# A change to a kernel

A Trainium2 kernel in Tile. Each change is traced through the code before it is run; then its result is given, and at the end why.

## The inputs

From the reference program:

~~~python
D_MODEL = 1024
BATCH = 1
SEQ = 512
DEPTH = 1
CTX_LEN = 256
GRID_W = 64
GLA_HEADS = 4
GLA_DK = 128
GLA_DV = 256
GLA_RANK = 16
GLA_TAU = 16.0
GLA_CHUNK = 64
GLA_QK = GLA_HEADS * GLA_DK
GLA_V = GLA_HEADS * GLA_DV
RET_HEADS = 4
RET_DK = 128
RET_DV = 256
RET_CHUNK = 128
RET_QK = RET_HEADS * RET_DK
RET_V = RET_HEADS * RET_DV
ROPE_BASE = 10000.0
N_GROUPS = 4
EXPERTS_PER_GROUP = 8
N_EXPERTS = N_GROUPS * EXPERTS_PER_GROUP
TOP_K = 2
EXPERT_FF = 256
MOE_BLOCK = 128
NORM_EPS = 1e-6
IN_SPLITS = (GLA_QK, GLA_QK, GLA_V, GLA_V, GLA_RANK, GLA_RANK,
             RET_QK, RET_QK, RET_V, RET_V, D_MODEL, D_MODEL)
IN_WIDTH = sum(IN_SPLITS)
kernel_name = 'hybrid_gla_retention_hmoe_dit_block'
_drawn_inputs = setup_inputs
def setup_inputs(seed: int = 0) -> dict:
    key = jax.random.key(seed)
    ks = jax.random.split(key, 24)
    def nrm(k, shape, scale):
        return jax.random.normal(k, shape, jnp.float32) * scale
    D = D_MODEL
    return {
        'x': nrm(ks[0], (BATCH, SEQ, D), 1.0),
        'c': nrm(ks[1], (BATCH, D), 1.0),
        'ctx': nrm(ks[2], (BATCH, CTX_LEN, D), 1.0),
        'c_ctx': nrm(ks[3], (D,), 1.0),
        'w_ada': nrm(ks[4], (DEPTH, D, 6 * D), D ** -0.5),
        'b_ada': nrm(ks[5], (DEPTH, 6 * D), 0.02),
        'norm_mix': 1.0 + nrm(ks[6], (DEPTH, D), 0.05),
        'norm_ffn': 1.0 + nrm(ks[7], (DEPTH, D), 0.05),
        'w_in': nrm(ks[8], (DEPTH, D, IN_WIDTH), D ** -0.5),
        'gla_lr_w': nrm(ks[9], (DEPTH, 2, GLA_RANK, GLA_QK), GLA_RANK ** -0.5),
        'gla_lr_b': nrm(ks[10], (DEPTH, 2, GLA_QK), 0.1),
        'gla_norm': 1.0 + nrm(ks[11], (DEPTH, GLA_DV), 0.05),
        'w_branch_gla': nrm(ks[12], (DEPTH, GLA_V, D), GLA_V ** -0.5),
        'w_branch_ret': nrm(ks[13], (DEPTH, RET_V, D), RET_V ** -0.5),
        'w_out': nrm(ks[14], (DEPTH, D, D), D ** -0.5),
        'w_router_group': nrm(ks[15], (DEPTH, D, N_GROUPS), D ** -0.5),
        'b_router_group': nrm(ks[16], (DEPTH, N_GROUPS), 0.01),
        'w_router_expert': nrm(ks[17], (DEPTH, D, N_EXPERTS), D ** -0.5),
        'b_router_expert': nrm(ks[18], (DEPTH, N_EXPERTS), 0.01),
        'w_expert_gate': nrm(ks[19], (DEPTH, N_EXPERTS, D, EXPERT_FF), D ** -0.5),
        'w_expert_up': nrm(ks[20], (DEPTH, N_EXPERTS, D, EXPERT_FF), D ** -0.5),
        'w_expert_down': nrm(ks[21], (DEPTH, N_EXPERTS, EXPERT_FF, D), EXPERT_FF ** -0.5),
        'norm_final': 1.0 + nrm(ks[22], (D,), 0.05),
    }
def setup_inputs(seed=0):
    import zlib
    import numpy as np
    out = dict(_drawn_inputs(seed))
    spreads = {}
    factors = {'b_router_group': 5.789, 'b_router_expert': 2.854, 'gla_lr_b': 2.741}
    for name, (base, spread) in spreads.items():
        noise = np.random.default_rng([zlib.crc32(name.encode()), seed]).standard_normal(out[name].shape)
        drawn = base * np.exp(spread * noise) if base else spread * noise
        out[name] = __import__('jax').numpy.asarray(drawn.astype(out[name].dtype))
    for name, factor in factors.items():
        out[name] = (out[name] * factor).astype(out[name].dtype)
    return out
~~~

## The kernel

This version passes the check below. Parts that the changes do not touch are left out, as marked.

~~~python
import math
from contextlib import ExitStack, nullcontext
from functools import partial
import numpy as np
import concourse.bass as bass
import concourse.tile as tile
from concourse import mybir
from concourse._compat import with_exitstack
F32 = mybir.dt.float32
F32R = mybir.dt.float32r
I32 = mybir.dt.int32
U8 = mybir.dt.uint8
U32 = mybir.dt.uint32
AF = mybir.ActivationFunctionType
OP = mybir.AluOpType
PSUM = bass.MemoryType.PSUM
D = 1024
T = 512
TC = 256
NK = 8
H = 4
DK = 128
DV = 256
EPS = 1e-6
# ... lines 25 to 30 stand in the diff
V_C, V_CC, V_NM, V_BA, V_GN, V_LB, V_N, V_N1 = 0, 8, 16, 24, 72, 74, 82, 72
K_ID, K_DM, K_QF, K_QB, K_KD, K_CO, K_SI, K_TR, K_N = 0, 128, 640, 1152, 1664, 1688, 2200, 2712, 2840
# ... lines 33 to 44 stand in the diff
LC = 3
# ... lines 46 to 51 stand in the diff
    k[:, K_ID:K_ID + 128] = np.eye(128)
    hh = np.arange(H, dtype=np.float64)
    lf, lb = np.log1p(-2.0 ** (-5.0 - hh)), np.log1p(-2.0 ** (-5.5 - hh))
    s, t = p[:, None].astype(np.float64), p[None, :].astype(np.float64)
# ... lines 56 to 66 left out
    for i, pos in enumerate((tt // 64, tt % 64)):
# ... lines 68 to 84 left out
def kernel_body(ctx: ExitStack, tc: tile.TileContext, io, dbg=None):
    nc = tc.nc
    dbg = dbg or {}
    sb = ctx.enter_context(tc.tile_pool(name="sb", bufs=1))
    ps = ctx.enter_context(tc.tile_pool(name="ps", bufs=1, space=PSUM))
    dram = ctx.enter_context(tc.tile_pool(name="dram", bufs=1, space=bass.MemoryType.DRAM))
    st_x, st_w = ExitStack(), ExitStack()
    px = st_x.enter_context(tc.tile_pool(name="px", bufs=1, side="right", reuse_waits="tile"))
    pw = st_w.enter_context(tc.tile_pool(name="pw", bufs=1, reuse_waits="tile"))
    def t4(shape, name, dt=F32):
        return sb.tile(shape, dt, name=name, tag="s4", bufs=N4)
    def t2(shape, name, dt=F32):
        return pw.tile(shape, dt, name=name, tag="s2", bufs=N2)
    def t1(shape, name, dt=F32):
        return pw.tile(shape, dt, name=name, tag="s1", bufs=N1)
    def small(n, name, bufs=4):
        return sb.tile([128, n], F32, name=name, bufs=bufs)
    def pj(shape=(128, 512)):
        return ps.tile(list(shape), F32, name="pj", bufs=4)
    def sc(shape=(128, 512)):
        return ps.tile(list(shape), F32, name="sc", bufs=4)
    def rsqrt(var, n, name, eng, half=False, plus=None):
        v, y, a = small(n, name + "v"), small(n, name + "y"), small(n, name + "a")
        if plus is None:
            nc.vector.tensor_scalar(v, var, EPS, None, op0=OP.add)
        else:
            nc.vector.scalar_tensor_tensor(v, var, EPS, plus, op0=OP.add, op1=OP.add)
        nc.vector.tensor_scalar(y.bitcast(I32), v.bitcast(I32), -0.5, float(0x5f3759df), op0=OP.mult, op1=OP.add)
        eng.tensor_scalar(v, v, -0.5, None, op0=OP.mult)
        for _ in range(3):
            if n == 1 and eng is nc.vector:
                eng.scalar_tensor_tensor(a, y, y, v, op0=OP.mult, op1=OP.mult)
            else:
                eng.tensor_mul(a, y, y)
                eng.tensor_mul(a, a, v)
            if eng is nc.vector:
                eng.scalar_tensor_tensor(y, a, 1.5, y, op0=OP.add, op1=OP.mult)
            else:
                eng.tensor_scalar(a, a, 1.5, None, op0=OP.add)
                eng.tensor_mul(y, y, a)
# ... lines 125 to 130 stand in the diff
    vT = sb.tile([128, V_N], F32, name="vT")
    def vectors(parts, a, b):
        vecs = t1([b - a, 128], "vecs")
        for name, at, n, q in parts:
            src = io[name]
            q.dma_start(vecs[at - a:at - a + n], bass.AP(tensor=src.tensor, offset=src.offset, ap=[[128, n], [1, 128]]))
        vp = sc()
        nc.tensor.transpose(vp[:, :b - a], vecs, ident[:b - a, :b - a])
        nc.vector.tensor_copy(vT[:, a:b], vp[:, :b - a])
    xin = [t4([128, D], f"xin{i}") for i in range(6)]
    def load_x(r):
        for i in r:
            src = io["x"][0, 128 * i:128 * (i + 1)] if i < 4 else io["ctx"][0, 128 * (i - 4):128 * (i - 3)]
# ... lines 144 to 177 left out
    last = {}
# ... lines 179 to 193 left out
    nc.vector.tensor_scalar(bsc, vT[:, V_BA + 8:V_BA + 16], 1.0, None, op0=OP.add)
    squares_in(range(2, 6))
    for a, b in ((0, 4), (4, 6)):
        va = small(b - a, f"xva{a}")
        nc.vector.tensor_scalar(va, ss[:, a:b], 1.0 / D, None, op0=OP.mult)
        rs = rsqrt(va, b - a, f"xr{a}", nc.vector)
        for i in range(a, b):
            nc.vector.tensor_scalar(xin[i], xin[i], rs[:, i - a:i - a + 1], None, op0=OP.mult)
    xt = {}
    mus = {}
    def modulation(j):
        pr = sc()
        for k, w in enumerate(ada_t.pop(j)):
            for n in range(2):
                nc.tensor.matmul(pr[:4, :256], scR[:, k].rearrange("p x a -> p (x a)"), w[n],
                                 start=(k == 0 and n == 0), stop=(k == NK - 1 and n == 1), skip_group_check=True)
        row = sb.tile([4, 256], F32, name="adarow", bufs=2)
        with nullcontext() if j else tc.issue_after(last["sq"].ins):
            (nc.vector.tensor_copy if j else nc.scalar.copy)(row, pr[:4, :256])
        pm = pr[:, 256:260].rearrange("p (a b) -> p a b", a=2)
        for a in range(2):
            nc.tensor.matmul(pm[:, a], row[:, 128 * a:128 * a + 128], sel, start=(a == 0), stop=True,
                             skip_group_check=True)
        mu = small(4, "mu", 3).rearrange("p (a b) -> p a b", a=2)
        nc.vector.tensor_scalar(mu[:, 0], pm[:, 0], vT[:, V_BA + j:V_BA + j + 1], None, op0=OP.add)
        nc.vector.tensor_scalar(mu[:, 1], pm[:, 1], bsc[:, j:j + 1], vT[:, V_NM + j:V_NM + j + 1],
                                op0=OP.add, op1=OP.mult)
        mus[j] = mu
    def modulated(j, b):
# ... lines 223 to 229 left out
        pt = sc((128, n * 128))
# ... lines 231 to 237 left out
    items = []
# ... lines 239 to 250 left out
    def mm_feat(accs, w, a, first, ks=range(4)):
# ... lines 252 to 262 left out
    def tok_block(src, col, X, with_ctx, done):
        st = {}
# ... lines 265 to 276 left out
    def feat_block(src, col, X, with_ctx, done):
        st = {}
# ... lines 279 to 292 left out
    gens = []
    B = {}
    def gates(pr):
        held, last = [], None
        for h in (2 * pr, 2 * pr + 1):
            bl, bc, ac = [], t2([128, 2, TC], "bc"), t2([128, 2, TC], "ac")
            for d in range(2):
                pl, pc = sc(), sc((128, TC))
                for w in (w2h, w2l):
                    lw = w[:, d, 128 * h:128 * (h + 1)]
                    nc.tensor.matmul(pl, lw, lrT[:, :T], start=(w is w2h), stop=(w is w2l))
                    nc.tensor.matmul(pc, lw, lrT[:, T:], start=(w is w2h), stop=(w is w2l))
                bias = vT[:, V_LB + 4 * d + h:V_LB + 4 * d + h + 1]
                bl.append(t2([128, T], "bl"))
                for p, n, dst, a in ((pl, T, bl[d], t2([128, T], "al")), (pc, TC, bc[:, d], ac[:, d])):
                    nc.vector.tensor_scalar(dst, p, bias, 0.0, op0=OP.add, op1=OP.min)
                    nc.scalar.activation(a, p, AF.Abs, bias=bias)
                    last = nc.scalar.activation(a, a, AF.Exp, scale=-1.0)
                    held.append((d, n, dst, a))
                yield
            B[h] = bl, bc
        for d, n, dst, a in held:
            with tc.issue_after(last.ins):
                nc.scalar.activation(a, a, AF.Ln, bias=1.0)
            nc.gpsimd.tensor_sub(dst, dst, a)
            if d == 0:
                nc.vector.tensor_tensor_scan(dst, smask[:, :n], dst, 0.0, OP.mult, OP.add)
            else:
                nc.vector.tensor_tensor_scan(dst[:, ::-1], smask[:, :n], dst[:, ::-1], 0.0, OP.mult, OP.add)
            yield
# ... lines 323 to 329 left out
    def gla_head(h):
# ... lines 331 to 337 left out
        for i in range(4):
            nc.scalar.activation(e[:, i], bc.rearrange("p d (c t) -> p (d c) t", t=128)[:, i], AF.Exp,
                                 scale=-1.0 / TAU, bias=tt[:, i:i + 1])
        e2 = e.rearrange("p (d c) t -> p d (c t)", d=2)
        nc.vector.tensor_mul(e2, e2, KC[h][:, None, :].to_broadcast([128, 2, TC]))
        pt = sc((128, 4, 128))
# ... lines 344 to 363 left out
        for d in range(2):
            e = t2([128, 3, 128], "ke")
            for i in range(3):
                c = i + d
                nc.scalar.activation(e[:, i], bl[d][:, 128 * c:128 * (c + 1)], AF.Exp,
                                     scale=-1.0 / TAU, bias=tl[:, 4 * d + c:4 * d + c + 1])
            nc.vector.tensor_mul(e, e, KK[h].rearrange("p (c t) -> p c t", t=128)[:, d:d + 3])
            pt = sc((128, 3, 128))
# ... lines 372 to 426 left out
        po = [sc((128, 2, 256)) for _ in range(2)]
# ... lines 428 to 437 left out
        rs = rsqrt(s2, 4, "gr", nc.gpsimd, half=True)
# ... lines 439 to 445 left out
    def ret_head(h):
# ... lines 447 to 496 left out
        po = [sc((128, 2, 256)) for _ in range(2)]
# ... lines 498 to 507 left out
        rs = rsqrt(mv[:, :, 1], 4, "rr", nc.gpsimd, half=True)
# ... lines 509 to 580 left out
    ada_b = [t4([128, D], f"adab{g}") for g in range(4)]
    def late_ada():
# ... lines 583 to 610 left out
        nc.sync.dma_start(nfb, bass.AP(tensor=io["norm_ffn"].tensor, offset=io["norm_ffn"].offset, ap=[[0, 128], [1, D]]))
        nc.vector.scalar_tensor_tensor(ada_b[2], ada_b[2], 1.0, nfb, op0=OP.add, op1=OP.mult)
# ... lines 613 to 631 left out
    hres = [None] * 4
# ... lines 633 to 654 left out
    def merge(br, j):
        def done(p0, p1):
            for f, p in enumerate((p0, p1)):
# ... lines 658 to 662 left out
                else:
                    nc.gpsimd.tensor_add(g, g, Y1.pop(i))
                    yh[i], yl[i] = (py[0].tile([128, T], F32R, name=f"y{a}{i}") for a in "hl")
                    nc.scalar.copy(yh[i], g)
# ... lines 667 to 675 left out
            return oT[8 * self.br + k][:, self.part]
    for br, (cm, wb) in enumerate(((C_MG, "w_branch_gla"), (C_MR, "w_branch_ret"))):
        for j in range(4):
            feat_block(w_in, cm + 256 * j, XL, False, keep_m(j))
# ... lines 680 to 686 stand in the diff
    nc.gpsimd.memset(rb[:, 4:8], -3.0e38)
    def iota(shape, name, pattern, base=0, mult=0):
        t = sb.tile(shape, F32, name=name)
        nc.gpsimd.iota(t, pattern=pattern, base=base, channel_multiplier=mult, allow_small_or_imprecise_dtypes=True)
        return t
    iot = iota([128, 128], "iot", [[1, 128]])
    tok1 = iota([128, 4, 1], "tok1", [[128, 4], [0, 1]], mult=1)
    blk = iota([128, 9], "blk", [[128, 9]])
    oh = sb.tile([128, 4, 2, 32], F32, name="oh")
    wk = sb.tile([128, 4, 2], F32, name="wk")
    pre = sb.tile([128, 4, 32], F32, name="pre")
# ... lines 698 to 702 left out
    os_ = sb.tile([128, 4, 32], F32, name="os")
# ... lines 704 to 706 left out
    SS, CN = {}, []
# ... lines 708 to 711 left out
    def squares(i, n, w):
        if n == 0:
            SS[i] = small(2, "hss", 4)
        nc.scalar.activation(w, hres[i][:, 512 * n:512 * (n + 1)], AF.Square, scale=1.0 / 32.0,
                             accum_out=SS[i][:, n:n + 1])
    def route_rows(i):
        r, ss, xf = hres[i], SS.pop(i), t4([128, D], "xf")
        hT = t4([128, NK, 128], "hT")
        pl = sc((128, 40))
        for b in range(2):
            pt = sc((128, 4, 128))
# ... lines 723 to 729 left out
        rs = rsqrt(ss[:, 0:1], 1, "xfr", nc.vector, plus=ss[:, 1:2])
# ... lines 731 to 738 left out
        nc.vector.scalar_tensor_tensor(l, pl, rs, rb, op0=OP.mult, op1=OP.add)
# ... lines 740 to 757 left out
    def gate_weights():
        ge, gw, e2, z = (sb.tile([128, 4] + sh, F32, name=n) for n, sh in (("ge", [4]), ("gw", []), ("e2", []), ("z", [])))
        nc.vector.tensor_sub(ge, lg[:, :, 0:4], mg[:, :, 0:1].to_broadcast([128, 4, 4]))
        nc.scalar.activation(ge, ge, AF.Exp)
        nc.vector.tensor_sub(e2, me[:, :, 1], me[:, :, 0])
        nc.scalar.activation(e2, e2, AF.Exp)
        nc.vector.tensor_reduce(gw, ge, axis=AX, op=OP.add)
        nc.vector.scalar_tensor_tensor(z, e2, 1.0, gw, op0=OP.add, op1=OP.mult)
        nc.vector.reciprocal(wk[:, :, 0], z)
        nc.vector.tensor_mul(wk[:, :, 1], wk[:, :, 0], e2)
# ... lines 768 to 779 left out
    def out_tiles(j, a, w):
# ... lines 781 to 783 left out
        for i in range(4):
# ... lines 785 to 792 left out
            add_rows(i, slice(512, 1024), p, w[:, 0])
# ... lines 794 to 796 left out
    n_wo = len(items)
    for j in range(2):
        out_stream(j)
    for j in range(2, 4):
        for a in range(2):
            items.append((wsrc(io["w_out"][0], 512 * a, 512 * a + 512, 256 * j, 256 * j + 256), partial(out_tiles, j, a)))
# ... lines 803 to 809 stand in the diff
        cn = CN[0]
        nc.vector.tensor_tensor_scan(starts[:, 1:], ones[:, :32], cn[:, 4], 0.0, OP.mult, OP.add)
        a, b = t4([128, 4, 32], "sta"), t4([128, 4, 2, 32], "stb")
        nc.vector.tensor_add(a, cn[:, 0:4], starts[:, None, 0:32].to_broadcast([128, 4, 32]))
        nc.vector.tensor_mul(b, a[:, :, None, :].to_broadcast([128, 4, 2, 32]), oh)
        nc.vector.tensor_reduce(cpos, b, axis=AX, op=OP.add)
        cp = cpos.rearrange("p i k -> p (i k)")
        ge = sb.tile([128, 8, 9], F32, name="cge")
        nc.vector.tensor_tensor(ge, cp[:, :, None].to_broadcast([128, 8, 9]), blk[:, None, :].to_broadcast([128, 8, 9]),
# ... lines 819 to 821 left out
        nc.vector.tensor_reduce(sm, ge[:, :, 1:9], axis=AX, op=OP.add)
        nc.gpsimd.tensor_sub(oj, ge[:, :, 0:8], ge[:, :, 1:9])
        nc.vector.scalar_tensor_tensor(sm, sm, -128.0, cp, op0=OP.mult, op1=OP.add)
        nc.gpsimd.tensor_mul(oj.rearrange("p (i k) j -> p i k j", k=2), oj.rearrange("p (i k) j -> p i k j", k=2),
                             tok1[:, :, :, None].to_broadcast([128, 4, 2, 8]))
        tab = sc((128, 8))
        P = t4([128, 8, 128], "P", F32R)
        for m in range(8):
            nc.vector.tensor_scalar(P[:, m], iot, sm[:, m:m + 1], None, op0=OP.is_equal)
            nc.tensor.matmul(tab, P[:, m], oj[:, m], start=(m == 0), stop=(m == 7))
        last["tok"] = nc.vector.tensor_copy(tokI, tab)
        nc.gpsimd.memset(XS[0][:, :, 1024:], 0.0)
        for j in range(8):
            fetch(j)
        nc.scalar.copy(ctl[:, 0:32], starts[0:1, 0:32])
        nc.scalar.copy(ctl[:, 32:64], cn[0:1, 4])
        nc.scalar.copy(pre, cn[:, 0:4])
# ... lines 839 to 845 stand in the diff
    bno = sb.tile([128, 1], F32, name="bno")
    nc.gpsimd.memset(bno, 0.0)
    pcol = iota([128, 1], "pcol", [[0, 1]], mult=1)
    rowI = sb.tile([128, 8], I32, name="rowI")
    def result_rows():
        t = tot.rearrange("p (a g) -> p g a", g=4)
        y = yst.rearrange("p (a g) -> p g a", g=4)
        w = y4()
        inc, tp = (w[:, a:a + 32].rearrange("p (g a) -> p g a", g=4) for a in (0, 32))
        pos = w[:, 64:192].rearrange("p (i e) -> p i e", i=4)
        row = w[:, 192:448].rearrange("p (i k e) -> p i k e", i=4, k=2)
        nc.vector.tensor_copy(tp, t)
        nc.vector.tensor_tensor_scan(inc.rearrange("p g a -> p (g a)"), ones[:, :32], tp.rearrange("p g a -> p (g a)"),
                                     0.0, OP.mult, OP.add)
# ... lines 860 to 881 stand in the diff
                                OP.is_gt)
        nc.vector.tensor_tensor_scan(cum, ones[:, :96], fl.rearrange("p l e -> p (l e)"), 0.0, OP.mult, OP.add)
        n = sb.tile([1, 1], I32, name="extra")
        nc.vector.tensor_copy(n, cum[0:1, 95:96])
        return nc.values_load(n, min_val=0, max_val=7)
    EX = {}
    def sorted_block(j):
        if j == 0:
            EX[0] = {"x": xk(0)}
        for b in range(2):
            p = sc((128, 4, 128))
            for k in range(4):
                kk = 4 * b + k
                nc.tensor.transpose(p[:, k], XG[j][:, 128 * kk:128 * (kk + 1)], ident)
            o = XS[0][:, 4 * b:4 * b + 4, 128 * j:128 * (j + 1)]
            if j == 0:
                h, l = EX[0]["x"]
                bs = slice(4 * b, 4 * b + 4)
                last[ACT] = nc.scalar.copy(h[:, bs], p)
                last[DVE] = nc.vector.tensor_sub(l[:, bs], p, h[:, bs])
            with after(ACT), after(DVE):
                if b or j == 0:
                    last["xs"] = nc.vector.tensor_copy(o, p)
                else:
                    nc.scalar.copy(o, p)
    IOff = bass.IndirectOffsetOnAxis
    def gather(buf, idx, rows, src=None):
        return nc.gpsimd.indirect_dma_start(out=buf, out_offset=None, in_=xf_d if src is None else src,
                                            in_offset=IOff(ap=idx, axis=0), bounds_check=rows - 1, oob_is_err=False)
    ACT, DVE, STE, SP = (getattr(mybir.EngineType, n) for n in ("Activation", "DVE", "Pool", "SP"))
    STQ = nc.gpsimd
    PM = []
    def after(eng):
        return tc.issue_after(last[eng].ins) if eng in last else nullcontext()
    RING = {}
    def ring(kind, n, size, make):
        r = RING.setdefault(kind, {})
        if n % size not in r:
            r[n % size] = make()
        return r[n % size]
    def m1k(name, n, dt=F32):
        return ring(name, n, 2, lambda: PM[0].tile([128, 256], dt, name=name, tag="m1", bufs=6))
    def y4(dt=F32):
        return PM[0].tile([128, D], dt, name="y", tag="y", bufs=4)
    def xe(e, dt=F32R):
        return PM[0].tile([128, D], dt, name="xe", tag=f"xe{e % 2}", bufs=2)
    def xk(e):
        return tuple(xe(e).rearrange("p (k t) -> p k t", t=128) for _ in range(2))
    def take(e):
        with after(ACT), after(DVE):
            s = nc.values_load(ctl[0:1, e:e + 1], engines=[ACT, DVE], min_val=0, max_val=1024)
        x = XS[0][:, :, bass.ds(s, 128)]
        h, l = xk(e)
        last[ACT] = nc.scalar.copy(h, x)
        last[DVE] = nc.vector.tensor_sub(l, x, h)
        EX[e] = {"x": (h, l)}
    def gate_up(e, a, u, w):
        st = EX[e]
        if a == 0 and u == 0:
            st["gu"] = pj((128, 2, 256))
        for k in range(4):
            kk = 4 * a + k
            for n, (xi, wi) in enumerate(P3):
                nc.tensor.matmul(st["gu"][:, u], st["x"][xi][:, kk], w[wi][:, k],
                                 start=(a == 0 and u == 0 and k == 0 and n == 0), stop=(a == 1 and k == 3 and n == 2),
                                 skip_group_check=True)
        if a == 1 and u == 0 and e + 1 < 32:
            take(e + 1)
        if a == 1 and u == 1:
            hid = m1k("hid", e)
# ... lines 952 to 956 left out
    def hidden(e):
        st = EX[e]
        p = sc((128, 2, 128))
        for k in range(2):
            nc.tensor.transpose(p[:, k], st["hid"][:, 128 * k:128 * (k + 1)], ident)
        hh, hl = (m1k(n, e, F32R).rearrange("p (k t) -> p k t", t=128) for n in ("hh", "hl"))
        nc.scalar.copy(hh, p)
        nc.vector.tensor_sub(hl, p, hh)
        st["h"] = hh, hl
    def down_proj(e, n2, w):
        st = EX[e]
        if n2 == 0:
            st["y"] = y4()
        p = pj()
        for k in range(2):
            for n, (xi, wi) in enumerate(P3):
                nc.tensor.matmul(p, st["h"][xi][:, k], w[wi][:, k], start=(k == 0 and n == 0),
                                 stop=(k == 1 and n == 2))
# ... lines 975 to 989 stand in the diff
        for q in range(0, 128, CH):
            d = stq.dma_start(ys_d[bass.ds(s + q, CH)], EX[e]["y"][q:q + CH], cond=c > q)
            for o in sts + [o for l in STS[-3:] for o in l]:
                tc.declare_no_dep(d.ins, o.ins, reason="rows of other slots")
            sts.append(d)
        last[STE] = sts[-1]
        STS.append(sts)
        del EX[e]
    for e in range(33):
        if e < 32:
            for a in range(2):
                for u, name in enumerate(("w_expert_gate", "w_expert_up")):
                    items.append((wsrc(io[name][0, e], 512 * a, 512 * a + 512, 0, 256), partial(gate_up, e, a, u)))
        if e:
            for n2 in range(2):
                items.append((wsrc(io["w_expert_down"][0, e - 1], 0, 256, 512 * n2, 512 * n2 + 512),
# ... lines 1006 to 1019 stand in the diff
                nc.gpsimd.dma_start(raw, src)
        else:
            last["load"] = nc.sync.dma_start(raw, src)
        raws[n] = raw
    def split_h(n):
        raw = raws[n]
        parts = []
        for a in range(2):
            if n_wo + 4 <= n < n_pre:
                m = n - n_wo - 4
                t = (y4(F32R) if a == 0 else xe(m // 2)).rearrange("p (k c) -> p k c", k=4)
            elif n < n_pre:
                t = t4(list(raw.shape), "wh" if a == 0 else "wl", F32R)
            else:
                t = ring("wh" if a == 0 else "wl", n - n_pre, SM + 1, lambda: t4([128, D], "wh" if a == 0 else "wl", F32R))
                t = t.rearrange("p (k c) -> p k c", k=raw.shape[1])
            parts.append(t)
        nc.scalar.copy(parts[0], raw)
# ... lines 1038 to 1049 stand in the diff
            state[key] += 1
    def pump(steps):
        while steps and gens:
            try:
                next(gens[0])
                steps -= 1
            except StopIteration:
                gens.pop(0)
    items[1:3] = items[2], items[1]
    head = 4
    banks = (pj, pj, pj), (pj, sc)
    upto("loaded", 1, load)
# ... lines 1062 to 1111 left out
    lrs = t4([128, NK, 4, 32], "lrs", F32R)
    for r in range(0, 4, 2):
        nc.scalar.copy(lrs[:, :, r], lrw)
        nc.vector.tensor_sub(lrs[:, :, r + 1], lrw, lrs[:, :, r])
    lrT = px.tile([128, T + TC], F32R, name="lrT")
    w2h, w2l = t4([128, 2, 512], "w2h", F32R), t4([128, 2, 512], "w2l", F32R)
    nc.scalar.copy(w2h, w2)
    nc.gpsimd.tensor_sub(w2l, w2, w2h)
    for X, at, n in ((XL, 0, T), (XC, T, TC)):
        p = pj()
        for k in range(NK):
            for xi in range(2):
                nc.tensor.matmul(p[:, :n], lrs[:, k].rearrange("p r c -> p (r c)"), X[xi][k],
# ... lines 1125 to 1188 stand in the diff
        oe, ol = sb.tile([128, 1], F32, name="oe"), sb.tile([128, 1], F32, name="ol")
        nc.vector.tensor_mul(v, big, iot[:, None, 0:32].to_broadcast([128, 3, 32]))
        nc.vector.tensor_reduce(oe, v.rearrange("p l e -> p (l e)"), axis=AX, op=OP.add)
        nc.vector.tensor_mul(v, big, blk[:, 1:4, None].to_broadcast([128, 3, 32]))
        nc.vector.tensor_reduce(ol, v.rearrange("p l e -> p (l e)"), axis=AX, op=OP.add)
        orw = sb.tile([128, 1], F32, name="orw")
        nc.vector.tensor_mul(v, big, yst[:, None, :].to_broadcast([128, 3, 32]))
        nc.vector.tensor_reduce(orw, v.rearrange("p l e -> p (l e)"), axis=AX, op=OP.add)
        nc.vector.scalar_tensor_tensor(orw, ol, pcol, orw, op0=OP.add, op1=OP.add)
        octl = sb.tile([1, 1], I32, name="octl")
        nc.vector.tensor_copy(octl, oe[0:1])
        e = nc.values_load(octl, min_val=0, max_val=31)
# ... lines 1201 to 1216 left out
        P = t4([128, 8, 128], "P")
# ... lines 1218 to 1226 left out
        xg = t4([128, D], "xg")
# ... lines 1228 to 1244 left out
        hid = t4([128, 256], "hid")
# ... lines 1246 to 1248 left out
        for k in range(2):
            nc.tensor.transpose(p[:, k], hid[:, 128 * k:128 * (k + 1)], ident)
        hT = t4([128, 2, 128], "hoT")
        nc.scalar.copy(hT, p)
        y = t4([128, D], "y")
        for n2 in range(2):
            w = t4([128, 2, 512], "raw")
            nc.sync.dma_start(w, io["w_expert_down"][0, bass.ds(e, 1), :, 512 * n2:512 * (n2 + 1)].rearrange(
                "o (k p) c -> p (o k) c", p=128))
            p = pj()
            for k in range(2):
                nc.tensor.matmul(p, hT[:, k], w[:, k], start=(k == 0), stop=(k == 1))
            cs = slice(512 * n2, 512 * (n2 + 1))
# ... lines 1262 to 1281 stand in the diff
def kernel(**inputs):
    import concourse.bacc as bacc
    from concourse.bass_utils import run_bass_kernel_spmd
    nc = bacc.Bacc("TRN2", target_bir_lowering=False, num_devices=1)
# ... lines 1286 to 1288 left out
    arrays, io = {}, {}
    for n, a in given.items():
        arrays[f"in_{n}"] = a
        io[n] = nc.dram_tensor(f"in_{n}", a.shape, mybir.dt.from_np(a.dtype), kind="ExternalInput").ap()
    io["out"] = nc.dram_tensor("out_0", (1, T, D), F32, kind="ExternalOutput").ap()
# ... lines 1294 to 1297 left out
~~~

## The check

Each version is built for the chip and then run in the instruction-level simulator with its race detector on. The run must end, and the outputs must be finite and agree with the reference within bounds. A version can fail by a data race, a semaphore race, a deadlock, NaN or inf, wrong values, a read of memory that it has not written, or a refusal by the build. The simulator fills memory that was never written with NaN and refuses most reads of bytes that still belong to an earlier tile. Tile gives a tile its slot at its first write; tiles of one tag take their slots in the order in which the code first writes them, while other ready work may be reordered; a deadlock over slots is found when the kernel is built. The race detector takes semaphore waits and drains, with what follows from them, as order. Queue order serves between TensorE's matmuls and transposes, except in the row-tile case below; on another engine it does not order a compute instruction's write after an earlier compute instruction's read, whatever the distance. It also counts as data races, when nothing orders them, two engines on one PSUM bank and 32-partition quadrant, reads included; two matmuls from different row tiles of one tiling mode into one bank and quadrant; and two Pool instructions in which different Q7 cores both read or both write the same 16 partitions, the cores being counted from each operand's start partition. A wait on an engine's compute instruction covers its earlier compute instructions. Most reads of SBUF or PSUM bytes last written under another tensor's name are refused, padding included.

## Change 1, to the kernel above

~~~diff
--- before.py
+++ after.py
@@ -25,6 +25,8 @@
 TAU = 16.0
 RSQ = DK ** -0.5
 NYS = 2 * T + 96
+ZROW = NYS + 128
+EL = 30
 LEVELS = (64, 32, 16, 8, 4, 2, 1)
 C_GQ, C_GK, C_GV, C_GG = 0, 512, 1024, 2048
 C_LR, C_RQ, C_RK, C_RV, C_RG, C_MG, C_MR = 3072, 3104, 3616, 4128, 5152, 6176, 7200
@@ -33,12 +35,9 @@
 N4 = 24
 N2 = 24
 N1 = 9
-NR = 9
-NY = 4
-NS = 3
-NE = 9
+NE = 10
 NR = 5
-SM = 4
+SM = 3
 SB = 3
 CH = 32
 PL = (0, 3)
@@ -46,6 +45,10 @@
 ML = (0, 2)
 NG = 3
 PUMP = 5
+ZI = 40
+LP = 4
+HD = 1
+ZP = (0, 1)
 def constants():
     k = np.zeros((128, K_N), np.float32)
     p = np.arange(128)
@@ -125,6 +128,16 @@
         if half:
             eng.tensor_scalar(y, y, 0.5, None, op0=OP.mult)
         return y
+    def rsqrt1(var, name):
+        v, y, a = small(1, name + "v"), small(1, name + "y"), small(1, name + "a")
+        nc.scalar.activation(y, var, AF.Sqrt, bias=eps)
+        nc.vector.tensor_scalar(v, var, EPS, -0.5, op0=OP.add, op1=OP.mult)
+        nc.vector.reciprocal(y, y)
+        nc.vector.scalar_tensor_tensor(a, y, y, v, op0=OP.mult, op1=OP.mult)
+        nc.vector.scalar_tensor_tensor(y, a, 1.5, y, op0=OP.add, op1=OP.mult)
+        return y
+    eps = sb.tile([128, 1], F32, name="eps")
+    nc.gpsimd.memset(eps, EPS)
     idt = sb.tile([128, 128], F32, name="idt")
     nc.scalar.dma_start(idt, io["k_consts"][:, K_ID:K_ID + 128])
     ident = idt
@@ -680,7 +693,7 @@
         for j in range(4):
             feat_block(io[wb][0], 256 * j, (Branch(br, 0), Branch(br, 1)), False, merge(br, j))
     xf_d = dram.tile([T, D], F32, name="xf_d")
-    ys_d = dram.tile([NYS + 128, D], F32, name="ys_d")
+    ys_d = dram.tile([ZROW + 1, D], F32, name="ys_d")
     wr = sb.tile([128, NK, 40], F32, name="wr")
     rb = sb.tile([128, 40], F32, name="rb")
     nc.gpsimd.memset(wr[:, :, 4:8], 0.0)
@@ -803,7 +816,7 @@
     n_pre = len(items)
     XS = []
     tokI = sb.tile([128, 8], I32, name="tokI")
-    ctl = sb.tile([1, 100], I32, name="ctl")
+    ctl = sb.tile([1, 96], I32, name="ctl")
     yst = sb.tile([128, 32], F32, name="yst")
     gap = iota([128, 4, 8], "gap", [[32, 4], [0, 8]])
     def sort_tokens():
@@ -839,7 +852,7 @@
         nc.scalar.copy(tot, cn[:, 4])
     XG = []
     def fetch(j):
-        XG.append(y4() if j < 4 else xe(1, F32) if j < 6 else t4([128, D], "xg"))
+        XG.append(y4() if j < 4 else xe(1, F32) if j < 6 else raw_slot(NE + NR + j - 6))
         last["fetch"] = gather(XG[j], tokI[:, j:j + 1], T)
     fl = sb.tile([128, 3, 32], F32, name="fl")
     cum = sb.tile([128, 96], F32, name="cum")
@@ -860,22 +873,15 @@
         nc.vector.tensor_add(inc, inc, gap)
         nc.vector.tensor_sub(y, inc, tp)
         nc.vector.tensor_copy(ctl[:, 64:96], yst[0:1])
-        nc.vector.tensor_copy(ctl[:, 96:100], inc[0:1, :, 7])
         nc.gpsimd.tensor_add(pos, pre, yst[:, None, :].to_broadcast([128, 4, 32]))
+        pl, at = (w[:, a:a + 8].rearrange("p (i e) -> p i e", e=2) for a in (456, 464))
+        nc.vector.tensor_scalar(at, pos[:, :, EL:], float(ZROW), None, op0=OP.subtract)
+        nc.vector.scalar_tensor_tensor(pl, pre[:, :, EL:], 128.0, at, op0=OP.is_lt, op1=OP.mult)
+        nc.vector.tensor_sub(pos[:, :, EL:], pos[:, :, EL:], pl)
         nc.gpsimd.tensor_mul(row, pos[:, :, None, :].to_broadcast([128, 4, 2, 32]), oh)
         rf = w[:, 448:456]
         nc.vector.tensor_reduce(rf, row.rearrange("p i k e -> p (i k) e"), axis=AX, op=OP.add)
         nc.vector.tensor_copy(rowI, rf)
-        z = y4()[0:32]
-        nc.gpsimd.memset(z, 0.0)
-        zs = []
-        for g in range(3):
-            with after(STE):
-                r = nc.values_load(ctl[0:1, 96 + g:97 + g], engines=[STE], min_val=0, max_val=2 * T + 64)
-            last[STE] = STQ.dma_start(ys_d[bass.ds(r, 32)], z)
-            for o in zs:
-                tc.declare_no_dep(last[STE].ins, o.ins, reason="rows of other groups")
-            zs.append(last[STE])
     STS = []
     def overflow():
         nc.vector.tensor_tensor(fl, tot[:, None, :].to_broadcast([128, 3, 32]), blk[:, 1:4, None].to_broadcast([128, 3, 32]),
@@ -975,15 +981,43 @@
         if n2 == 0 and e + 1 < 32:
             hidden(e + 1)
         cs = slice(512 * n2, 512 * (n2 + 1))
-        nc.vector.tensor_mul(st["y"][:, cs], p, ada_b[3][:, cs])
-        if n2 == 1:
-            if e:
-                store(e - 1)
-            if e == 31:
-                store(e)
+        if e < EL:
+            nc.vector.tensor_mul(st["y"][:, cs], p, ada_b[3][:, cs])
+            if n2 == 1:
+                if e:
+                    store(e - 1)
+                if e == EL - 1:
+                    store(e)
+        else:
+            if n2 == 0:
+                YL[e - EL] = xe(e), xe(e)
+            h, l = YL[e - EL]
+            nc.vector.scalar_tensor_tensor(st["y"][:, cs], p, LS["w"][:, e - EL:e - EL + 1], ada_b[3][:, cs],
+                                           op0=OP.mult, op1=OP.mult)
+            nc.scalar.copy(h[:, cs], st["y"][:, cs])
+            nc.vector.tensor_sub(l[:, cs], st["y"][:, cs], h[:, cs])
+    YL, LS = {}, {}
+    def last_rows():
+        w = y4(F32R).rearrange("p (e i t) -> p e i t", e=2, i=4)
+        wt, we = small(16, "wt", 1).rearrange("p (i k e) -> p i k e", k=2, e=2), small(8, "we", 1)
+        nc.vector.tensor_mul(wt, oh[:, :, :, EL:], wk[:, :, :, None].to_broadcast([128, 4, 2, 2]))
+        nc.vector.tensor_add(we.rearrange("p (i e) -> p i e", e=2), wt[:, :, 0], wt[:, :, 1])
+        pw = sc((128, 2))
+        for e in range(2):
+            pt = sc((128, 4, 128))
+            for i in range(4):
+                hot = sb.tile([128, 128], F32, name="hot", bufs=2)
+                nc.vector.tensor_scalar(hot, iot, pre[:, i, EL + e:EL + e + 1],
+                                        os_[:, i, EL + e:EL + e + 1], op0=OP.is_equal, op1=OP.mult)
+                nc.tensor.transpose(pt[:, i], hot, ident)
+                nc.tensor.matmul(pw[:, e:e + 1], hot, we[:, 2 * i + e:2 * i + e + 1],
+                                 start=(e == 0 and i == 0), stop=(e == 1 and i == 3), skip_group_check=True)
+            nc.scalar.copy(w[:, e], pt)
+        LS["w"], LS["T"] = sb.tile([128, 2], F32, name="slotw"), w
+        nc.vector.tensor_copy(LS["w"], pw)
     def store(e):
-        ste, stq = (STE, STQ) if e < 31 else (SP, nc.sync)
-        with after(STE) if e < 31 else tc.issue_after(last["load"].ins):
+        ste, stq = (STE, STQ) if e < EL - 1 else (SP, nc.sync)
+        with after(STE) if e < EL - 1 else tc.issue_after(last["load"].ins):
             s = nc.values_load(ctl[0:1, 64 + e:65 + e], engines=[ste], min_val=0, max_val=NYS)
             c = nc.values_load(ctl[0:1, 32 + e:33 + e], engines=[ste], min_val=0, max_val=512)
         sts = []
@@ -1006,14 +1040,18 @@
                               partial(down_proj, e - 1, n2)))
     raws, staged = {}, {}
     state = {"loaded": 0, "split": 0}
+    order = list(range(NG)) + [NE + NR, NE + NR + 1] + list(range(NG, NE + NR))
+    def raw_tile(m):
+        return raw_slot(m if m < NE + NR else order[(m - NE - NR) % (NE + NR + 2)])
+    def raw_slot(s):
+        return ring("raw", s, NE + NR + 2, lambda: PM[0].tile([128, D], F32, name="raw", tag="m4", bufs=NR)
+                    if NE <= s < NE + NR else t4([128, D], "raw"))
     def load(n):
         src = items[n][0]
         if n < n_pre:
             raw = t4([128, src.shape[1], src.shape[2]], "raw")
         else:
-            m = n - n_pre
-            raw = ring("raw", m, NE + NR, lambda: t4([128, D], "raw") if m < NE
-                       else PM[0].tile([128, D], F32, name="raw", tag="m4", bufs=NR))
+            raw = raw_tile(n - n_pre)
             raw = raw.rearrange("p (k c) -> p k c", k=src.shape[1])
         if 0 <= n - n_pre - NE - NR < NG:
             with tc.issue_after(last["fetch"].ins):
@@ -1038,12 +1076,12 @@
         staged[n] = tuple(parts)
     def split_l(n):
         h, l = staged[n]
-        eng = nc.gpsimd if n > n_pre + SB and (n - n_pre) % 6 in PL else nc.vector
+        eng = nc.gpsimd if n > n_pre + SB and (n - n_pre) % 6 in PL and n < len(items) - LP else nc.vector
         return eng.tensor_sub(l, raws.pop(n), h)
     def split(n):
         split_h(n)
         split_l(n)
-    py, st_y = [], ExitStack()
+    py, st_y, st_s = [], ExitStack(), ExitStack()
     def upto(key, n, f):
         while state[key] <= min(n, len(items) - 1):
             f(state[key])
@@ -1125,64 +1163,10 @@
                                  start=(k == 0 and xi == 0), stop=(k == NK - 1 and xi == 1))
         nc.vector.tensor_copy(lrT[:, at:at + n], p[:, :n])
         nc.vector.tensor_sub(lrT[64:128, at:at + n], p[64:128, :n], lrT[64:128, at:at + n])
-    ada = late_ada()
-    gens.append(gates(0))
-    n_mr = n_wo - 8
-    for i in range(head - 2, len(items)):
-        if i == len(items) - 8:
-            with tc.issue_after(last[DVE].ins):
-                extra = overflow()
-            nfin = ring("raw", len(items) - n_pre, NE + NR, None)
-            nc.scalar.dma_start(nfin, bass.AP(tensor=io["norm_final"].tensor, offset=io["norm_final"].offset,
-                                              ap=[[0, 128], [1, D]]))
-        if i == n_mr:
-            st_x.close()
-            py.append(st_y.enter_context(tc.tile_pool(name="py", bufs=1, side="right", reuse_waits="tile")))
-        if i == n_wo - 4:
-            for j in range(4):
-                hres[j] = t4([128, D], "hres")
-                nc.scalar.dma_start(hres[j], io["x"][0, 128 * j:128 * (j + 1)])
-        if i == n_wo:
-            st_w.close()
-            PM.append(ctx.enter_context(tc.tile_pool(name="pm", bufs=1, reuse_waits="tile")))
-        if i < n_pre:
-            upto("loaded", min(i + 4 if i < n_wo else i + 5, n_pre - 1), load)
-            upto("split", min(i + 2 if i < n_wo else i + 3, n_pre - 1), split)
-            if i >= n_wo + 2:
-                upto("loaded", n_pre + NE + NR - 1, load)
-        if i == n_pre:
-            st_y.close()
-            XS.append(ctx.enter_context(tc.tile_pool(name="pxs", bufs=1, side="right", reuse_waits="tile")).tile(
-                [128, NK, 1152], F32, name="XS"))
-            with tc.issue_after(last["route"].ins):
-                for n in range(i, i + SB):
-                    split_h(n)
-            sort_tokens()
-            with tc.issue_after(last["tok"].ins):
-                for n in range(i, i + SB):
-                    first = split_l(n)
-                gate_weights()
-            state["split"] = i + SB
-            with tc.issue_after(first.ins):
-                sorted_block(0)
-        if i >= n_pre:
-            upto("split", i + SM, split)
-            upto("loaded", i + NE + NR + SM, load)
-        if i >= head:
-            items[i][1](staged.pop(i))
-            if i == n_pre:
-                for j in range(1, 4):
-                    sorted_block(j)
-            elif i == n_pre + 1:
-                for j in range(4, 8):
-                    sorted_block(j)
-                with tc.issue_after(last["xs"].ins):
-                    result_rows()
-            if i < n_pre:
-                pump(PUMP)
-                if i >= 12:
-                    next(ada, None)
-    with tc.For_i(0, extra, 1) as b:
+    def overflow_block(po):
+        def t4(shape, name, dt=F32):
+            big = math.prod(shape[1:]) == D
+            return po.tile(shape, dt, name=name, tag="b4" if big else name, bufs=8 if big else 1)
         nc.vector.tensor_scalar(bno, bno, 1.0, None, op0=OP.add)
         big, v = (t4([128, 3, 32], n) for n in ("big", "bigv"))
         nc.vector.scalar_tensor_tensor(big, cum.rearrange("p (l e) -> p l e", l=3), bno, fl, op0=OP.is_equal, op1=OP.mult)
@@ -1262,20 +1246,128 @@
             nc.vector.tensor_mul(y[:, cs], p, ada_b[3][:, cs])
         nc.gpsimd.indirect_dma_start(out=ys_d, out_offset=IOff(ap=orow, axis=0), in_=y, in_offset=None,
                                      bounds_check=NYS - 1, oob_is_err=False)
-    Y = []
-    for i in range(4):
-        Y.append((t4([128, D], "ya"), t4([128, D], "yb")))
-        for k in range(2):
-            gather(Y[i][k], rowI[:, 2 * i + k:2 * i + k + 1], NYS, ys_d[0:NYS])
-    for i, (ya, yb) in enumerate(Y):
-        s1 = small(1, "fs")
-        nc.vector.scalar_tensor_tensor(ya, ya, wk[:, i, 0:1], hres[i], op0=OP.mult, op1=OP.add)
-        nc.vector.scalar_tensor_tensor(ya, yb, wk[:, i, 1:2], ya, op0=OP.mult, op1=OP.add)
-        nc.scalar.activation(yb, ya, AF.Square, scale=1.0 / 32.0, accum_out=s1)
-        rs = rsqrt(s1, 1, "fr", nc.vector)
-        nc.gpsimd.tensor_mul(hres[i], ya, nfin)
-        nc.scalar.activation(ya, hres[i], AF.Copy, scale=rs)
-        nc.sync.dma_start(io["out"][0, 128 * i:128 * (i + 1)], ya)
+    def gather_results(pool, tag="y"):
+        y = []
+        for i in range(4):
+            y.append(tuple(pool.tile([128, D], F32, name=f"y{i}{k}", tag=tag, bufs=8) for k in range(2)))
+            for k in range(2):
+                g = gather(y[i][k], rowI[:, 2 * i + k:2 * i + k + 1], ZROW + 1, ys_d)
+                if i == k == 0:
+                    for o in [o for l in STS[-4:] for o in l]:
+                        tc.add_manual_dep(g.ins, o.ins.name, mybir.DependencyInfo(
+                            mybir.DependencyClass.Sync, mybir.DependencyReason.DATA), reason="rows of all slots")
+        return y
+    def results(Y):
+        P = {}
+        def combine(i, n, e):
+            cs = slice(512 * n, 512 * (n + 1))
+            if e == 0:
+                P[i, n] = sc() if i < 2 else pj()
+                if i >= HD:
+                    nc.tensor.matmul(P[i, n], ident, hres[i][:, cs], start=True, stop=False)
+            for x in YL[e]:
+                nc.tensor.matmul(P[i, n], LS["T"][:, e, i], x[:, cs], start=(i < HD and e == 0 and x is YL[e][0]),
+                                 stop=(e == 1 and x is YL[e][1]))
+        for i in range(4):
+            for e in range(2):
+                for n in range(2):
+                    combine(i, n, e)
+        for i, (ya, yb) in enumerate(Y):
+            s1 = small(1, "fs")
+            if i < HD:
+                nc.vector.scalar_tensor_tensor(ya, ya, wk[:, i, 0:1], hres[i], op0=OP.mult, op1=OP.add)
+                nc.vector.scalar_tensor_tensor(ya, yb, wk[:, i, 1:2], ya, op0=OP.mult, op1=OP.add)
+            for n in range(2):
+                cs = slice(512 * n, 512 * (n + 1))
+                if i < HD:
+                    nc.vector.tensor_add(ya[:, cs], ya[:, cs], P[i, n])
+                else:
+                    nc.vector.scalar_tensor_tensor(ya[:, cs], ya[:, cs], wk[:, i, 0:1], P[i, n], op0=OP.mult, op1=OP.add)
+            if i >= HD:
+                nc.vector.scalar_tensor_tensor(ya, yb, wk[:, i, 1:2], ya, op0=OP.mult, op1=OP.add)
+            nc.scalar.activation(yb, ya, AF.Square, scale=1.0 / 32.0, accum_out=s1)
+            rs = rsqrt1(s1, "fr")
+            if i in ZP:
+                nc.gpsimd.tensor_mul(yb, ya, nfin)
+                nc.scalar.activation(ya, yb, AF.Copy, scale=rs)
+            else:
+                nc.vector.scalar_tensor_tensor(ya, ya, rs, nfin, op0=OP.mult, op1=OP.mult)
+            nc.sync.dma_start(io["out"][0, 128 * i:128 * (i + 1)], ya)
+    ada = late_ada()
+    gens.append(gates(0))
+    n_mr = n_wo - 8
+    for i in range(head - 2, len(items)):
+        if i == len(items) - 8:
+            with tc.issue_after(last[DVE].ins):
+                extra = overflow()
+            nfin = raw_tile(len(items) - n_pre)
+            nc.scalar.dma_start(nfin, bass.AP(tensor=io["norm_final"].tensor, offset=io["norm_final"].offset,
+                                              ap=[[0, 128], [1, D]]))
+        if i == n_mr:
+            st_x.close()
+            py.append(st_y.enter_context(tc.tile_pool(name="py", bufs=1, side="right", reuse_waits="tile")))
+        if i == ZI:
+            zero = t4([128, D], "zero")
+            nc.gpsimd.memset(zero, 0.0)
+            for r in range(0, ZROW + 1, 128):
+                n = min(128, ZROW + 1 - r)
+                nc.scalar.dma_start(ys_d[r:r + n], zero[:n])
+        if i == n_wo - 4:
+            for j in range(4):
+                hres[j] = t4([128, D], "hres")
+                nc.scalar.dma_start(hres[j], io["x"][0, 128 * j:128 * (j + 1)])
+        if i == n_wo:
+            st_w.close()
+            PM.append(ctx.enter_context(tc.tile_pool(name="pm", bufs=1, reuse_waits="tile")))
+        if i < n_pre:
+            upto("loaded", min(i + 4 if i < n_wo else i + 5, n_pre - 1), load)
+            upto("split", min(i + 2 if i < n_wo else i + 3, n_pre - 1), split)
+            if i >= n_wo + 2:
+                upto("loaded", n_pre + NE + NR - 1, load)
+        if i == n_pre:
+            st_y.close()
+            XS.append(st_s.enter_context(tc.tile_pool(name="pxs", bufs=1, side="right", reuse_waits="tile")).tile(
+                [128, NK, 1152], F32, name="XS"))
+            with tc.issue_after(last["route"].ins):
+                for n in range(i, i + SB):
+                    split_h(n)
+            sort_tokens()
+            with tc.issue_after(last["tok"].ins):
+                for n in range(i, i + SB):
+                    first = split_l(n)
+                gate_weights()
+            state["split"] = i + SB
+            with tc.issue_after(first.ins):
+                sorted_block(0)
+        if i >= n_pre:
+            upto("split", i + SM, split)
+            upto("loaded", n_pre + NE + NR + NG - 1 if i < n_pre + 2 else i + NE + NR + 2 + SM, load)
+        if i == len(items) - 24:
+            last_rows()
+        if i == len(items) - 4:
+            st_s.close()
+            st_f = ExitStack()
+            pf = st_f.enter_context(tc.tile_pool(name="pf", bufs=1, side="right", reuse_waits="tile"))
+            Y = gather_results(pf)
+        if i >= head:
+            items[i][1](staged.pop(i))
+            if i == n_pre:
+                for j in range(1, 4):
+                    sorted_block(j)
+            elif i == n_pre + 1:
+                for j in range(4, 8):
+                    sorted_block(j)
+                with tc.issue_after(last["xs"].ins):
+                    result_rows()
+            if i < n_pre:
+                pump(PUMP)
+                if i >= 12:
+                    next(ada, None)
+    results(Y)
+    st_f.close()
+    with tc.tile_pool(name="po", bufs=1, side="right") as po, tc.For_i(0, extra, 1):
+        overflow_block(po)
+        results(gather_results(po, "b4"))
 _INS = ['x', 'c', 'ctx', 'c_ctx', 'w_ada', 'b_ada', 'norm_mix', 'norm_ffn', 'w_in', 'gla_lr_w', 'gla_lr_b',
         'gla_norm', 'w_branch_gla', 'w_branch_ret', 'w_out', 'w_router_group', 'b_router_group',
         'w_router_expert', 'b_router_expert', 'w_expert_gate', 'w_expert_up', 'w_expert_down', 'norm_final']
~~~

### Trace

1. Hunks in order.
 - Constants: ZROW = 1120 + 128 = 1248, EL = 30; NE 9 to 10, SM 4 to 3, NR stays 5, `N4 = 24` unchanged; ZI, LP, HD, ZP added.
 - `rsqrt1` and `eps` (small SBUF tiles, ScalarE Sqrt).
 - `ys_d` becomes [1249, D]; `ctl` becomes [1, 96].
 - `fetch`: j = 6, 7 move from fresh `t4` tiles to `raw_slot(15)` and `raw_slot(16)`.
 - `result_rows`: experts 30 and 31 are redirected to row ZROW; the gap zeroing is removed.
 - `down_proj`, `last_rows`, `store`: the last two experts stay on chip in `xe` tiles, with a one-hot table in a `y` tile.
 - `load`: a ring of 17 raws with a permuted order; `split_l` gets the LP limit.
 - The main loop moves below the helpers and gains `zero`, `gather_results`, `results` and pools `pf` and `po`.

2. `ctl` loses columns 96 to 99. Their readers were the removed `values_load(ctl[0:1, 96 + g:97 + g]...)`. The remaining reads, `e` up to 31, `64 + e` up to 93 and `32 + e` up to 61, fit in 96. Closed.

3. Is every row of `ys_d` written before a gather? At i = 40, rows 0, 128, ..., 1152 are written in 128-row pieces, nine of them ending at row 1151, and the tenth has n = min(128, 1249 - 1152) = 97, ending at row 1248. `zero[:n]` is memset first. The gather bound is `ZROW + 1`, so index 1248 is legal and holds zeros. Closed by the `range(0, ZROW + 1, 128)` loop.

4. Redirect arithmetic: `at = pos - 1248`, `pl = (pre < 128) * at`, `pos -= pl`. For pre = 5 the row becomes 1248; for pre = 130 it stays. All integers lie far below 2^24. Columns 456:464 and 464:472 of `w` follow `rf` at 448:456, so nothing overlaps. Slots run group-major (e % 4, then e // 4), so expert 26's padded tail may spill into 30's rows, but rows with pre below 128 are no longer read there. Closed.

5. On-chip combine. `hot[token, slot]` is transposed into `w[:, e, i]` as [slot, token], which is the stationary operand for `YL` rows [slot, col], giving [token, col]. `pw[:, e]` takes `hot` as stationary and `we` column 2i + e, giving the weight per slot. In `pw`, only e = 0, i = 0 has start. The PSUM page of the Trainium skill says a `first_mm` clears the bits of the whole bank and that a later matmul overwrites where the bit is clear. Column 1 is untouched until e = 1, i = 0, which therefore overwrites. Closed.

6. `y` tag, 4 slots: `w` is held from item len - 24. After it come y27, y28, y29, y30, y31. y30 needs a slot released among y27 to y29; `store(27)` is issued in `down_proj(28, 1)`, before `down_proj(30, 0)`. With slots taken from a free pool this proceeds. For `xe0`, YL[0] replaces the x of expert 30 after `gate_up(30, ...)`; for `xe1`, YL[1] replaces expert 31's after `gate_up(31, ...)`. Closed.

7. Raw ring order: m = 0..14 take slots 0..14; m = 15, 16, 17 take 0, 1, 2; m = 18, 19 take 15, 16; m = 20 takes 3. Loads stop at m = 17 while i < n_pre + 2, and `sorted_block(6)` and `(7)` read slots 15 and 16 at i = n_pre + 1. At i = n_pre + 2, loads reach m = 22 (slot 5) and splits have reached m = 5. Middle trip, i = n_pre + 100: load 120 replaces raw 103, just split. Last: `nfin` is m = 192, index 177 % 17 = 7, slot 5, previously m = 175, already split. Contents are right. Closed as to contents; slot capacity is a separate question.

8. How many `s4` slots do these rings hold? `raw_slot` uses PM only for `NE <= s < NE + NR`, that is 10..14. Slots 0..9 and 15, 16 go to `t4([128, D], "raw")`: 12 tiles of tag `s4`. `split_h` creates `ring("wh" ..., n - n_pre, SM + 1, lambda: t4(...))` for both wh and wl: 2 × 4 = 8 tiles. `hres[j] = t4([128, D], "hres")` adds 4, and `ada_b[3]`, from `[t4([128, D], f"adab{g}") ...]`, adds 1. Sum: 12 + 8 + 4 + 1 = 25, against `bufs=N4` with N4 = 24.

9. Does the same count agree with the passing version? There: raws 9, wh and wl 2 × 5 = 10, hres 4, adab3 1, total 24 = N4, exactly full. Its two `xg` tiles were short-lived and gave their slots back. The change saves 2 (SM), adds 1 (NE) and turns the two short-lived `xg` tiles into permanent ring members, so the net is +1.

10. Can any of the 25 be gone when the last one is first written? A ring returns the same tile object, so it keeps its slot until its last access in the code. Raw slots are all used again for m = 175..191; wh and wl rings until m = 188..191. `hres` is read in `results`, both by `ident` matmuls and by i = 0's vector add. `ada_b[3]` is read in `down_proj(31, ...)`. None ends before expert 31.

11. First writes by hand. Before `n_pre`: adab3 1, hres 4, raws 0..9, total 15 once earlier tiles die. At i = n_pre: `split_h` for m = 0, 1, 2 gives wh 3, total 18. `sort_tokens` uses `sta`, `stb`, P for a while, then `fetch(6)` and `fetch(7)` take two permanent slots: 20. `split_l` gives wl 3: 23, once P is gone. Then `upto("split", i + SM, split)` splits m = 3: its wh part makes 24 and its wl part would be the 25th. That wl tile gets no slot.

12. Following that wait: the `gate_up` of m = 3 (expert 0, a = 1, u = 1) reads `w[wi]` through P3, so it needs wl 3. TensorE work for later items and the later splits follow it, and the releases wait for m = 175 and beyond, or for `results`. The wl waits for a release that lies behind itself. Reordering of ready work cannot help, since the last access of each of the other 24 tiles depends on that wl. One limit: lines 583 to 610 and 613 to 631 are left out, so a rebinding of `ada_b[3]` there cannot be excluded, but the printed allocation and use both name it.

13. Remaining places. `rsqrt1`: `v = (var + EPS) * -0.5`, y = 1/sqrt, one Newton step `(a + 1.5) * y`; right. `results` takes 4 `sc` and 4 `pj` banks, each its own tile. `hres` is no longer overwritten, so repetition inside the overflow loop starts from intact rows. The scaled down-projection has one PSUM tensor input, `p`, with SBUF for the rest. `pf` holds 8 × 4 KiB = 32 KiB after the 36 KiB `pxs` closes. The first gather gets explicit Sync edges from the last four store lists. No fault in these.

14. Forecast: the numerical redesign holds together, but tag `s4` must hold 25 tiles at once in 24 slots from the split of m = 3 on, whatever the schedule. The build should find a deadlock over slots. The only doubt is the unseen lines that touch `ada_b`.

Verdict before the run: it deadlocks (chance of passing: 21 in 100).

### Result

The version deadlocked.

~~~text
DeadlockException: Deadlock detected!
Tile hot_11684 (needed by I-11685, InstTensorScalarPtr from kernel.py::1010) is waiting for a slot of tag 'hot' (without tag= or offset=, a tile's tag is its name) of pool 'sb' (bufs=2); all of that tag's slots are held by hot_11676, hot_11680.
Tile wl_7957 (needed by I-7959, InstTensorTensor from kernel.py::1080) is waiting for a slot of tag 's4' of pool 'sb' (bufs=24); all of that tag's slots are held by adab3_175, hres_6964, hres_6966, hres_6968, hres_6970, raw_7255, raw_7257, raw_7259, raw_7261, raw_7263, raw_7265, raw_7267, raw_7269, raw_7271, raw_7273, raw_7911, raw_7915, wh_7844, wh_7847, wh_7850, wh_7956, wl_7845, wl_7848, wl_7851.
Tile xe_8203 (needed by I-8205, InstTensorCopy from kernel.py::941) is waiting for a slot of tag 'xe0' of pool 'pm' (bufs=2); all of that tag's slots are held by xe_7938, xe_7939.
If the tiles on a line above must be live at the same time, raise bufs= for their tag or give some of them another tag.
  line 1386, in kernel: with tile.TileContext(nc) as tc:
~~~

## Trying a fix

Steps 8 and 11 found this: `wl_7957` is the 25th `s4` tile, and the message's 24 holders are adab3, 4 `hres`, 12 `raw`, 4 `wh` and 3 `wl`. Returning NE to 9 removes one permanent raw without enlarging SBUF; waits for `hot` and `xe0` likely follow.

~~~diff
--- before.py
+++ after.py
@@ -36,5 +36,5 @@
 N2 = 24
 N1 = 9
-NE = 10
+NE = 9
 NR = 5
 SM = 3
~~~

The `s4` rings now need 11 + 8 + 4 + 1 = 24 tiles, exactly N4. Ring length and load distance both follow NE, so load i + 19 replaces raw i + 3, already split; `fetch` uses slots 14 and 15, and `nfin` slot 2 after m = 176. No space is added. The remaining risk is a fault in the new tail or overflow loop that the deadlock hid. Chance of passing: 84 in 100.

The patched version passed the check.

The run confirms that 24 `s4` tiles suffice and that no hidden fault fails the check; the patched version was not run on a chip. The patch cures the fault by taking back `NE = 10` alone. It gives up one raw of load lead, 16 ring slots instead of 17, and keeps the rest of the change. `N4 = 25`, untested, would need 4 KiB more per partition. The patched version left the slots of `hot` and `xe0` as they were, and it built.

## Why change 1 failed

The deciding rule is the one that the message applies: a tile whose tag has all its slots held waits for a release, and here each release lies behind the waiting tile itself. The build finds this while it orders the instructions.

Before the change the long-lived tiles filled the tag exactly, and the two `xg` tiles were short-lived: with `SM = 4` the fifth `wh` and `wl` could take their slots once `sorted_block(6)` and `sorted_block(7)` had read them.

On a chip. The build stops while the instructions are being ordered, so no program exists and nothing reaches a chip.

The trace in hindsight. Steps 8, 9, 11 and 12 decided it: the count and the missing fourth `wl` are what the message shows.

Step 10 is false in "None ends before expert 31": 192 weight loads follow `n_pre`, and the raw of m = 176 holds `down_proj(28, 0)` weights in a ring slot that is not loaded again. It ends earlier, though still far behind m = 3.

Step 12 left open a rebinding of `ada_b[3]` in left-out lines; `adab3_175` among the holders settles that it still holds a slot. The `hot` and `xe0` waits were not foreseen. The patched version removes only the shortage of `s4` and builds, which fits their being consequences.

To carry over. When a change adds tiles to a tag or makes its short-lived tiles live longer, add up every tile of that tag that must be live at once, ring by ring, against its `bufs`. Then find the first write for which no slot is left and ask whether any holder is released without it.
